# A change to a kernel

A Trainium2 kernel in Tile. Each change is traced through the code before it is run; then its result is given, and at the end why.

## The inputs

From the reference program:

~~~python
D_MODEL = 1024
BATCH = 1
SEQ = 2048
DEPTH = 1
DEC_BATCH = 1
DEC_SEQ = 32
PAST_LEN = 2048
CHUNK = 64
W_A = D_MODEL // 4
W_B = D_MODEL // 4
W_C = D_MODEL // 4
W_D = D_MODEL // 4
MIX_WIDTH = W_A + W_B + W_C + W_D
POOL_WINDOWS = (2, 4, 8, 16)
N_POOL = 4
POOL_GW = W_A // N_POOL
POOL_HIST = 15
H_B = 4
DH_B = W_B // H_B
BAND_CHUNKS = 8
ATTN_WINDOW = BAND_CHUNKS * CHUNK
REL_CLIP = 256
H_C = 4
DK_C = W_C // H_C
DV_C = W_C // H_C
CONV_W = 4
QKV_C = 3 * W_C
H_D = 4
DK_D = W_D // (2 * H_D)
DV_D = W_D // H_D
WK_D = H_D * DK_D
GLA_RANK = 16
GLA_GATE_NORM = 16.0
D_FF = 4 * D_MODEL
EPS = 1e-6
NEG_INF = -1e30
PROJ_SIZES = (W_A, 3 * W_B, QKV_C, W_C, H_C, H_C, WK_D, WK_D, W_D, W_D, GLA_RANK)
IN_COLS = W_A + 3 * W_B + QKV_C + W_C + 2 * H_C + 2 * WK_D + 2 * W_D + GLA_RANK
kernel_name = 'hybrid_streaming_encoder_step'
_drawn_inputs = setup_inputs
def setup_inputs(seed: int = 0) -> dict:
    key = jax.random.key(seed)
    ks = jax.random.split(key, 32)
    f32 = jnp.float32
    def nrm(i, shape, scale):
        return scale * jax.random.normal(ks[i], shape, f32)
    l_b = min(ATTN_WINDOW, PAST_LEN)
    dt = jnp.exp(jax.random.uniform(ks[20], (DEPTH, H_C), f32, math.log(1e-3), math.log(1e-1)))
    return {
        'x_prompt': nrm(0, (BATCH, SEQ, D_MODEL), 1.0),
        'x_sample': nrm(1, (DEC_BATCH, DEC_SEQ, D_MODEL), 1.0),
        'cache_pool': nrm(2, (DEPTH, DEC_BATCH, POOL_HIST, W_A), 1.0),
        'cache_attn_k': nrm(3, (DEPTH, DEC_BATCH, H_B, l_b, DH_B), 1.0),
        'cache_attn_v': nrm(4, (DEPTH, DEC_BATCH, H_B, l_b, DH_B), 1.0),
        'state_conv': nrm(5, (DEPTH, DEC_BATCH, CONV_W - 1, QKV_C), 1.0),
        'state_delta': nrm(6, (DEPTH, DEC_BATCH, H_C, DK_C, DV_C), DK_C ** -0.5),
        'state_gla': nrm(7, (DEPTH, DEC_BATCH, H_D, DK_D, DV_D), 1.0),
        'attn_norm_g': 1.0 + nrm(8, (DEPTH, D_MODEL), 0.05),
        'w_in': nrm(9, (DEPTH, D_MODEL, IN_COLS), D_MODEL ** -0.5),
        'pool_w': nrm(10, (DEPTH, N_POOL, POOL_GW, POOL_GW), POOL_GW ** -0.5),
        'pool_scale': 1.0 + nrm(11, (DEPTH, W_A), 0.1),
        'rel_bias': nrm(12, (DEPTH, H_B, 2 * REL_CLIP + 1), 0.5),
        'conv_w': nrm(13, (DEPTH, CONV_W, QKV_C), CONV_W ** -0.5),
        'a_log': jnp.log(jax.random.uniform(ks[14], (DEPTH, H_C), f32, 1.0, 16.0)),
        'dt_bias': dt + jnp.log(-jnp.expm1(-dt)),
        'delta_norm_g': 1.0 + nrm(15, (DEPTH, DV_C), 0.05),
        'gla_w_gk': nrm(16, (DEPTH, GLA_RANK, WK_D), GLA_RANK ** -0.5),
        'gla_b_gk': nrm(17, (DEPTH, WK_D), 0.1),
        'gla_norm_g': 1.0 + nrm(18, (DEPTH, DV_D), 0.05),
        'w_out': nrm(19, (DEPTH, MIX_WIDTH, D_MODEL), MIX_WIDTH ** -0.5),
        'mlp_norm_g': 1.0 + nrm(21, (DEPTH, D_MODEL), 0.05),
        'w_up': nrm(22, (DEPTH, D_MODEL, D_FF), D_MODEL ** -0.5),
        'w_down': nrm(23, (DEPTH, D_FF, D_MODEL), 0.5 * D_FF ** -0.5),
        'final_norm_g': 1.0 + nrm(24, (D_MODEL,), 0.05),
    }
def setup_inputs(seed=0):
    import zlib
    import numpy as np
    out = dict(_drawn_inputs(seed))
    spreads = {}
    factors = {'rel_bias': 3.312,
     'delta_norm_g': 4.427,
     'gla_norm_g': 4.211,
     'pool_scale': 2.687,
     'mlp_norm_g': 3.393}
    for name, (base, spread) in spreads.items():
        noise = np.random.default_rng([zlib.crc32(name.encode()), seed]).standard_normal(out[name].shape)
        drawn = base * np.exp(spread * noise) if base else spread * noise
        out[name] = jnp.asarray(drawn.astype(out[name].dtype))
    for name, factor in factors.items():
        out[name] = (out[name] * factor).astype(out[name].dtype)
    return out
~~~

## The kernel

This version passes the check below. Parts that the changes do not touch are left out, as marked.

~~~python
import math
from contextlib import ExitStack
import numpy as np
import concourse.bass as bass
import concourse.tile as tile
from concourse import mybir
F32 = mybir.dt.float32
F32R = mybir.dt.float32r
BF16 = mybir.dt.bfloat16
U8 = mybir.dt.uint8
AF = mybir.ActivationFunctionType
ALU = mybir.AluOpType
AX = mybir.AxisListType
PSUM = bass.MemoryType.PSUM
DRAM = bass.MemoryType.DRAM
P = 128
D = 1024
SEQ = 2048
NS = 32
NBLK = 4
# ... lines 21 to 31 left out
def _consts():
# ... lines 33 to 50 left out
    put("inv16", 1.0 / np.minimum(win[:, :, None], np.arange(1, 17)[None, None, :]))
    put("chunk", (p[:, None] // 64) == np.arange(2)[None, :])
    put("hm", (p[:, None] // 32) == np.arange(4)[None, :])
    put("par", ((p[:, None] // 32) % 2) == np.arange(2)[None, :])
# ... lines 55 to 60 stand in the diff
        kw = {} if bufs is None else {"bufs": bufs}
        self.t = pool.tile(shape, F32, name=f"{tag}_{k.uid()}", tag=tag, **kw)
        self.done = set()
        self.last = None
    def mm(self, out, r0, m, lhsT, rhs, bank=0):
        qs = {(bank, q) for q in range(r0 // 32, (r0 + m + 31) // 32)}
        have = qs & self.done
        assert not have or have == qs
        self.done |= qs
        return self.order(self.k.nc.tensor.matmul(out, lhsT, rhs, start=not have, stop=True, skip_group_check=True))
    def tr(self, out, src, n):
        return self.order(self.k.nc.tensor.transpose(out, src, self.k.c["ident"][:n, :n]))
    def order(self, ins):
        if self.last is not None:
            self.k.tc.add_manual_dep(
                ins.ins, self.last.ins.name,
                mybir.DependencyInfo(mybir.DependencyClass.NoSync, mybir.DependencyReason.DATA),
                reason="order in a bank")
        self.last = ins
        return ins
def bc(ap, shape):
    return ap.broadcast_to(shape)
class K:
    def __init__(self, tc, a):
        self.tc, self.nc, self.a = tc, tc.nc, a
        self.n = 0
# ... lines 87 to 93 stand in the diff
        return self.n
    def spawn(self, gen, must=True):
        w = next(gen, None)
        if w is not None:
            self.jobs.append([gen, w, must])
    def tick(self):
        for j in list(self.jobs):
            j[1] -= 1
            if j[1] <= 0:
                w = next(j[0], None)
                if w is None:
                    self.jobs.remove(j)
                else:
                    j[1] = w
    def drain(self, all=False):
        while any(j[2] or all for j in self.jobs):
            self.tick()
    def store(self, dst, src, wait=2, key=None):
        self.todo[key] = self.todo.get(key, 0) + 1
        def later():
            yield wait
            self.nc.scalar.dma_start(dst, src)
            self.todo[key] -= 1
        self.spawn(later())
    def ready(self, *keys):
        return all(k in self.done and not self.todo.get(k) for k in keys)
    def setup(self, ctx):
        nc, tc, a = self.nc, self.tc, self.a
        nc.scalar.preload_act_table_set("natural_log_exp_and_others")
        cp = ctx.enter_context(tc.tile_pool(name="cst", bufs=1))
        self.cp = cp
        self.dp = ctx.enter_context(tc.tile_pool(name="dram", bufs=1, space=DRAM))
        self.x2d = self.dp.tile([SEQ + NS, D], F32, name="x2d", tag="x2d")
# ... lines 127 to 131 left out
        self.c = {n: c[:, lo:hi] for n, (lo, hi) in _C.items() if hi <= NKEEP}
# ... lines 133 to 139 left out
        self.ld = pool("ld", 4)
# ... lines 141 to 174 left out
    def bias(self):
        nc, a = self.nc, self.a
        bd = self.dp.tile([4, P, 768], F32, name="bd", tag="bd")
        nb = self.nb
        for h in range(4):
            ex, ec = self.sgt(), self.sgt()
            nc.sync.dma_start(ex[:, 0:384], bc(a["rel_bias"][h:h + 1, 0:384], [P, 384]))
            yield 3
            nc.gpsimd.tensor_scalar(ex[:, 0:384], ex[:, 0:384], -1.0, None, ALU.mult)
            nc.gpsimd.tensor_copy(ec[:, 0:384], bc(ex[:, 0:1], [P, 384]))
# ... lines 185 to 190 left out
        for h in range(4):
            src = flat[h, 127:127 + 767 * P].rearrange("(p n) -> p n", n=767)[:, 0:640]
            nc.sync.dma_start(nb[:, h], src)
        nc.gpsimd.memset(nb[0:64, :, 576:640], BIG)
        nc.gpsimd.memset(nb[64:128, :, 0:64], BIG)
        self.done.add("st")
    def rstd(self, x, n):
        nc = self.nc
        j = self.sgt(528).bitcast(BF16)[:, 0:D]
        s = self.nk.tile([P, 1], F32, name="ss", tag="ss", bufs=4)
# ... lines 201 to 204 left out
    def split(self, hi, lo, src, scale=None, eng=None):
        nc = self.nc
        if scale is None:
            nc.scalar.copy(hi, src)
            (eng or nc.vector).tensor_tensor(lo, src, hi.bitcast(F32), ALU.subtract)
        else:
            nc.scalar.activation(hi, src, AF.Copy, scale=scale)
            nc.vector.scalar_tensor_tensor(lo, src, scale, hi.bitcast(F32), ALU.mult, ALU.subtract)
    def wtile(self):
        return self.wt.tile([P, 4 * 280], F32R, name="wt", tag="wt")
    def wdma(self, src, ncols):
        out = []
        for q in range(2):
            raw = self.ld.tile([P, 4 * 280], F32, name="ldt", tag="ld")[:, 0:4 * ncols]
# ... lines 219 to 244 stand in the diff
        w = sum(ns)
        for k2 in range(4):
            ps = PT(self, pool, [P, 512], tag)
# ... lines 248 to 253 left out
            for kk in range(2):
                k = 2 * k2 + kk
                self.split(dst[:, k, 0, o:o + w], dst[:, k, 1, o:o + w], ps.t[:, kk * w:kk * w + w], g[:, k:k + 1])
            yield 0.5 * len(ns)
    def xrows(self, b, u):
        if u == 0:
            xs = [self.ld.tile([P, 4 * 280], F32, name="xt", tag="ld")[:, 0:D] for _ in range(2)]
# ... lines 261 to 263 left out
        for z, x in enumerate(xs):
            self.nc.sync.dma_start(x, self.a["x_prompt_t"][2 * b + u][:, 4 * z:4 * z + 4, :])
        return xs
    def xnorm(self, b, xs, n):
        nc = self.nc
        add = nc.vector
        acc = None
        for x in xs:
            for z in range(0, 4, 2):
                sq = self.sgt()[:, 0:2 * n].rearrange("p (k n) -> p k n", k=2)
                nc.scalar.activation(sq, x[:, z:z + 2], AF.Square)
                if acc is None:
                    acc = sq
                else:
                    add.tensor_tensor(acc, acc, sq, ALU.add)
        f = acc[:, 0]
        add.tensor_tensor(f, f, acc[:, 1], ALU.add)
        yield 4
        ps = self.aux()
        ps.mm(ps.t[:, 0:n], 0, P, self.c["ones"], f)
        nc.scalar.activation(f, ps.t[:, 0:n], AF.Ln, bias=self.eps, scale=1.0 / D)
        nc.scalar.activation(f, f, AF.Exp, scale=-0.5)
        for x in xs:
            if b:
                nc.gpsimd.tensor_tensor(x, x, bc(f.unsqueeze(1), [P, 4, n]), ALU.mult)
            else:
                for z in range(4):
                    nc.vector.tensor_tensor(x[:, z], x[:, z], f, ALU.mult)
    def xsplit(self, xs, o, n):
        hT = self.hT.rearrange("p (k z n) -> p k z n", k=8, z=2)
        for k in range(8):
            self.split(hT[:, k, 0, o:o + n], hT[:, k, 1, o:o + n], xs[k // 4][:, k % 4], self.ag[:, k:k + 1])
    def gemm_fm(self, w, ct, hT, b, odd, halves):
        cs = slice(128 * ct, 128 * ct + 128)
        if b:
            ps = PT(self, self.pg, [P, 512], "g")
            for ts in (slice(0, 256), slice(256, 512)) if halves else (slice(0, 512),):
                for k in range(8):
                    hi, lo = w[k]
# ... lines 303 to 312 stand in the diff
            pt = [(S, S.t[:, 0:256], 0), (S, S.t[:, 512:800], 1)]
        else:
            pt = [(q, q.t[:, 0:w], 0) for w, q in ((256, PT(self, self.pg, [P, 512], "g")), (288, PT(self, self.pg, [P, 512], "g")))]
        for z, (q, t, bank) in enumerate(pt):
            ts = slice(256 * z, 256 + 288 * z)
            for k in range(8):
                hi, lo = w[k]
# ... lines 320 to 327 stand in the diff
        ps = PT(self, self.pg, [P, 512], "g")
        for k in range(8):
            hi, lo = w[k]
# ... lines 331 to 336 stand in the diff
            return self.wk.tile([P, 48], F32, name="sgs", tag="sgs", bufs=8)[:, 0:min(w, 48)]
        return self.wk.tile([P, 528], F32, name="sg", tag="sg", bufs=self.nsg)[:, 0:w]
    def aux(self):
        return PT(self, self.pa, [P, 512], "a")
    def spill_fm(self, seg, b, idx, src, n, key):
# ... lines 342 to 344 left out
        self.store(dst, src.rearrange("p (t w) -> p t w", w=w), key=(key, seg, b))
    def spill_tm(self, seg, t, idx, src, m, key):
        self.store(self.tmd[seg][t, 0:m, idx, :], src, key=(key, seg, t // 4))
# ... lines 348 to 364 stand in the diff
        nc.gpsimd.tensor_tensor(acc, acc, e, ALU.mult)
        return acc
    def l2(self, seg, b, x, ct, n):
        nc = self.nc
        sq = self.sgt(n=n)[:, :n]
        nc.scalar.activation(sq, x, AF.Square)
        yield 4
        ps = self.aux()
        ps.mm(ps.t[:, :n], 0, P, self.c["bones"], sq)
        nc.scalar.activation(sq, ps.t[:, :n], AF.Ln, bias=self.eps)
        nc.scalar.activation(sq, sq, AF.Exp, scale=-0.5)
        nc.vector.scalar_tensor_tensor(x, x, 0.125 if ct < 2 else 1.0, sq, ALU.mult, ALU.mult)
        self.spill_fm(seg, b, 6 + ct, x, n, "c")
    def silu_tm(self, ps, g, m):
        nc = self.nc
        t = self.sgt()
        x, e = t[:m, 0:256], t[:m, 256:512]
        nc.scalar.activation(e, ps, AF.Exp, scale=-1.0)
        nc.vector.tensor_tensor(x.rearrange("p (h d) -> p h d", d=64), ps.rearrange("p (h d) -> p h d", d=64),
                                bc(g[:m].unsqueeze(1), [m, 4, 64]), ALU.mult)
# ... lines 385 to 388 left out
    def stage_in(self, b):
        nc, a = self.nc, self.a
# ... lines 391 to 397 stand in the diff
            raws = self.wdma(src[0], 256)
            self.xnext2 = self.xrows(0, 1)
            xs = self.tl.tile([P, D], F32, name="x0", tag="lc", bufs=1)[:, 0:8 * NS].rearrange("p (k n) -> p k n", k=8)
            xs = [xs[:, 0:4], xs[:, 4:8]]
            for z in range(2):
                nc.sync.dma_start(xs[z], a["x_sample_t"][:, 4 * z:4 * z + 4])
# ... lines 404 to 410 stand in the diff
                next(g)
        ws = {0: self.wnext}
        for seg, n in segs:
            abl[seg] = self.res.tile([P, max(1, n // 128), 24], F32, name="abl", tag=f"abl{seg}")
            tail[seg] = self.res.tile([P, 6, 3], F32, name="tail", tag=f"tail{seg}", bufs=2)
        ptail[0] = self.z3 if b == 0 else self.tail
        if b == 0:
            hist, hc = self.sgt(), (self.sgt(), self.sgt())
            nc.sync.dma_start(hist[0:15, 0:256], a["cache_pool"])
            for z in range(2):
                nc.sync.dma_start(hc[z][0:3, 0:384], a["state_conv"][:, 384 * z:384 * z + 384])
            ptail[1] = self.res.tile([P, 6, 3], F32, name="stail", tag="tail1", bufs=2)
            uh = self.res.tile([P, 2, 16], F32, name="uhs", tag="uh", bufs=2)
            def history():
                yield 1
                ps = self.aux()
                for q in range(2):
                    ps.tr(ps.t[:, 16 * q:16 * q + 15], hist[0:15, 128 * q:128 * q + 128], 15)
# ... lines 429 to 434 left out
        def sink_c(piece):
            def f(seg, n, ct, pieces):
                c6 = 2 * (piece - 3) + ct
                x = self.conv(pieces, n, c6, ptail[seg], tail[seg])
# ... lines 439 to 448 left out
        def sink_u(seg, n, ct, pieces):
            for ps, o, m in pieces:
                nc.scalar.copy(ua[seg][:, ct, 16 + o:16 + o + m], ps[:, :m])
        def sink_fm(idx, scales, key):
            def f(seg, n, ct, pieces):
                x = self.sgt(n=n)[:, :n]
                for ps, o, m in pieces:
                    if scales[ct] is None:
                        nc.vector.tensor_copy(x[:, o:o + m], ps[:, :m])
                    else:
                        nc.scalar.mul(x[:, o:o + m], ps[:, :m], scales[ct])
                self.spill_fm(seg, b, idx + ct, x, n, key)
            return f
        def sink_tm(idx, eng, key):
            def f(seg, i, t, m, ps):
                x = self.sgt()[:m, 0:256]
                (nc.scalar.copy if eng else nc.vector.tensor_copy)(x, ps[:m, 0:256])
                self.spill_tm(seg, t, idx, x, m, key)
            return f
        sinks = {("fm", 3): sink_c(3), ("fm", 4): sink_c(4), ("fm", 5): sink_c(5), ("zab", 0): sink_z,
                 ("tm", 0): sink_tm(0, 1, "a"), ("fm", 1): sink_fm(2, (-0.125, -0.125), "a"), ("fm", 2): sink_fm(4, (None, None), "a"),
                 ("tm", 1): sink_tm(2, 0, "g"), ("tm", 2): sink_g, ("fm", 6): sink_fm(12, (32 ** -0.5, None), "g"), ("fm", 0): sink_u}
        nfm = 0
        last = len(order) - 1
        ends = {m: max(order.index(k) for k in ks) for m, ks in (("z", [("zab", 0)]), ("a", [("tm", 0), ("fm", 1), ("fm", 2)]),
                                                                ("g", [("tm", 1), ("tm", 2), ("fm", 6)]))}
# ... lines 475 to 481 stand in the diff
                    norms = [self.xnorm(b + 1, self.xnext, 256)]
                    self.spawn(norms[0])
                elif z == last:
# ... lines 485 to 491 stand in the diff
                    ua[seg] = self.res.tile([P, 2, 16 + n], F32, name="ua", tag=f"ua{seg}")
                    if seg == 1:
# ... lines 494 to 498 left out
            if key[0] == "fm":
                gs = []
                for ct in range(2):
                    nfm += 1
                    gs.append(self.gemm_fm(w, ct, hT, b, nfm % 2 and ("a", 0, 0) not in self.done, z == 0))
                if z == 0:
                    for g in gs:
                        if b == 0 and g is gs[1]:
                            for n in norms:
# ... lines 508 to 525 stand in the diff
                                    pass
                                self.xsplit((self.xnext, self.xnext2)[i - 2], (0, 256)[i - 2], 256)
            for mark, e in ends.items():
                if z == e:
                    for seg, n in segs:
                        self.done.add((mark, seg, b))
            if key[0] == "zab":
                self.tail = tail[0]
                for seg, n in segs:
                    self.decay(seg, b, abl[seg], n)
                    self.spawn(self.gla_pre(seg, b, abl[seg], n))
                def pre_jobs():
                    while any(self.todo.get(("c", seg, b)) for seg, _ in segs):
                        yield 1
                    yield from self.delta_pre(b)
                self.spawn(pre_jobs())
            if key == ("fm", 0):
                for seg, n in segs:
                    if seg == 0 and b + 1 < NBLK:
                        self.uh = self.res.tile([P, 2, 16], F32, name="uh", tag="uh", bufs=2)
                        nc.vector.tensor_copy(self.uh, ua[0][:, :, n:n + 16])
                    self.spawn(self.pool_mix(seg, b, ua[seg], n, seg == 0 and b == 0), False)
        for seg, n in segs:
            if seg == 1:
                self.spawn(self.rows_out(ua[1], tail[1], n, a["o_pool_s"], a["o_conv_s"]), False)
            elif b == NBLK - 1:
                self.spawn(self.rows_out(ua[0], tail[0], n, a["o_pool_p"], a["o_conv_p"]), False)
    def pool_mix(self, seg, b, ua, n, first):
# ... lines 554 to 556 left out
        for q in range(2):
            u = ua[:, q]
            s2 = self.sgt(w=528, n=n)
            s4 = self.sgt(w=528, n=n)
            g.tensor_tensor(s2[:, 1:L], u[:, 1:L], u[:, 0:L - 1], ALU.add)
            if q == 0:
                g.tensor_tensor(s4[64:, 3:L], s2[64:, 3:L], s2[64:, 1:L - 2], ALU.add)
                g.tensor_copy(s4[:64, 16:L], s2[:64, 16:L])
            else:
                g.tensor_tensor(s4[:, 3:L], s2[:, 3:L], s2[:, 1:L - 2], ALU.add)
                g.tensor_tensor(s2[:, 7:L], s4[:, 7:L], s4[:, 3:L - 4], ALU.add)
                g.tensor_tensor(s4[64:, 16:L], s2[64:, 16:L], s2[64:, 8:L - 8], ALU.add)
# ... lines 569 to 609 left out
        S.done = set()
# ... lines 611 to 624 left out
        return self.wk.tile([P, 256], F32, name="sqo", tag="sqo", bufs=3)
# ... lines 626 to 685 left out
        ps = self.aux()
# ... lines 687 to 692 left out
    def decay(self, seg, b, z, n):
# ... lines 694 to 697 left out
        g, be, e = t[:m, :, 0:4], t[:m, :, 4:8], t[:m, :, 8:12]
# ... lines 699 to 708 left out
        v.reciprocal(be, e)
        self.gb[seg][b] = (g, be, t[:, :, 16:20])
    def delta_pre(self, b):
        nc = self.nc
        v, wk, C = nc.vector, self.dk, self.c
# ... lines 714 to 718 left out
        def load(seg, T, t, m, cs, nch):
            c = self.tl.tile([P, 6, P], F32, name="lc", tag="lc", bufs=1, padded_shape=[P, 8, P])
            nc.sync.dma_start(c[:, :, :m], self.fmd[seg][T, :, 6:12, 0:m])
            return c
        def sums(seg, T, t, m, cs, nch):
            g = self.gb[seg][b][0][:, t]
            gt = wk.tile([P, 4, P], F32, name="gt", tag="gt")
            nc.gpsimd.tensor_tensor(gt[:m, :, :m], bc(g.unsqueeze(2), [m, 4, m]), bc(C["triu"][:m, :m].unsqueeze(1), [m, 4, m]), ALU.mult)
            return gt
        nxt = sums(*ent[0])
        c = load(*ent[0])
        yield 1
        for z, (seg, T, t, m, cs, nch) in enumerate(ent):
            chs = [slice(64 * q, 64 * q + cs) for q in range(nch)]
            g, be, egl = (x[:, t] for x in self.gb[seg][b])
# ... lines 734 to 741 left out
            dec = wk.tile([P, 4, 64], F32, name="dec", tag="dec")
            for q, ch in enumerate(chs):
                v.tensor_tensor(dec[ch, :, :cs], pbv[ch, :, 64 * q:64 * q + cs], bc(G[ch].unsqueeze(2), [cs, 4, cs]), ALU.subtract)
            eg = wk.tile([P, 2, P], F32, name="eg", tag="eg")
            for rr in range(2):
                nc.scalar.activation(eg[64 * rr:64 * rr + 64, :, :m], pbv[64 * rr:64 * rr + 64, rr::2, :m], AF.Exp)
            v.scalar_tensor_tensor(dec[:m, :, :cs], dec[:m, :, :cs], 0.0, bc(C["maskT"][:m, :cs].unsqueeze(1), [m, 4, cs]), ALU.min, ALU.add)
# ... lines 749 to 755 stand in the diff
            self.store(self.fmd[seg][T, :, 15:19, 0:m], qke[:, :, :m], key=("d", seg, b))
            if z + 1 < len(ent):
                nxt = sums(*ent[z + 1])
            yield 1
            kvq = wk.tile([P, 3, 4, 64], F32, name="kvq", tag="kvq", padded_shape=[P, 4, 4, 64])
            at = wk.tile([P, 4, 64], F32, name="at", **({"tag": "at", "bufs": 4} if seg == 0 else {"tag": "U"}))
            if cs < 64:
                v.memset(kvq[:m, 2], 0.0)
            for rr in range(2):
# ... lines 765 to 773 left out
                v.tensor_tensor(kvq[:m, 2, rr::2, :cs], pv[:m, 0, :, :cs], dec[:m, rr::2, :cs], ALU.mult)
                v.tensor_tensor(at[:m, rr::2, :cs], pv[:m, 1, :, :cs], db[:m, rr::2, :cs], ALU.mult)
                if rr == 0:
                    v.tensor_tensor(kvq[:m, 0], h4(pq.t[:m, 256:512]), bc(dec[:m, :, cs - 1:cs], [m, 4, 64]), ALU.mult)
                else:
                    nc.scalar.copy(kvq[:m, 1], h4(pq.t[:m, 256:512]))
            self.store(self.tmd[seg][T, 0:m, 4:7, :], kvq[:m].rearrange("p x h j -> p x (h j)"), key=("d", seg, b))
# ... lines 781 to 784 left out
            ats.append(at)
            if z + 1 < len(ent):
                c = load(*ent[z + 1])
            yield 1
        f2 = lambda x: x.rearrange("p i l -> p (i l)")
        B = self.tl.tile([P, 32, 32], F32, name="B", tag="lc", bufs=1)
# ... lines 791 to 794 left out
        tp = wk.tile([P, 256], F32, name="tp", tag="db")
# ... lines 796 to 817 left out
        for z, (seg, T, t, m, cs, nch) in enumerate(ent):
            U = wk.tile([P, 4, 64], F32, name="U", tag="U")
# ... lines 820 to 840 left out
        for seg in {e[0] for e in ent}:
            self.done.add(("d", seg, b))
    def load_delta(self, seg, t, n):
# ... lines 844 to 846 left out
        tk = self.tl.tile([P, 5, 4, 64], F32, name="ltk", tag="ltk")
# ... lines 848 to 850 left out
    def delta(self, seg, tiles, nch, cs):
        nxt = self.load_delta(seg, tiles[0], nch * cs)
        yield
        for t in tiles:
            cur = nxt
            if t != tiles[-1]:
                nxt = self.load_delta(seg, t + 1, nch * cs)
            yield from self.delta_tile(seg, t, nch, cs, *cur)
    def delta_tile(self, seg, t, nch, cs, qke, tk):
# ... lines 860 to 862 left out
        v, wk = nc.vector, self.dc
        qe, ke = qke[:, 0:2], qke[:, 2:4]
        kd, vt, qk, U = (tk[:, z] for z in range(4))
        be, egl = (x[:, t % 4] for x in self.gb[seg][t // 4][1:3])
# ... lines 867 to 942 left out
        wk = self.gk
# ... lines 944 to 988 left out
    def gla(self, seg, tiles, nch, cs):
        nc = self.nc
        st = self.sg[seg]
        v, wk, C = nc.vector, self.gk, self.c
# ... lines 993 to 1055 left out
        for seg in range(2):
# ... lines 1057 to 1077 left out
        ps = self.aux()
# ... lines 1079 to 1093 left out
        ps = self.aux()
# ... lines 1095 to 1106 left out
    def out_proj(self, groups):
        nc, a = self.nc, self.a
        free = [self.hT[:, 2048 * z:2048 * z + 2048].rearrange("p (k z n) -> p k z n", k=8, z=2) for z in range(4)]
        queue = [t for g in groups for t in g]
        place = {}
        def load():
            if not queue or queue[0] < 16 and not free:
                return
            t = queue[0]
            m, seg, q, _, _ = self.out_tile(t)
            if not self.ready(*(("mix", seg, q, kt) for kt in (0, 2, 4, 6))) or self.todo.get(("mix", seg, q)):
                return
            queue.pop(0)
            y = self.ld.tile([P, 4 * 280], F32, name="yt", tag="ld")
            yv = y[:, 0:8 * m].rearrange("p (k w) -> p k w", k=8)
            nc.sync.dma_start(yv, self.mixd[seg][q, :, :, 0:m])
            h = free.pop(0) if t < 16 else self.hT[:, 8192:].rearrange("p (k z n) -> p k z n", k=8, z=2)
            self.split(h[:, :, 0, 0:m], h[:, :, 1, 0:m], yv)
            place[t] = h
        def xload(q, t):
            m, seg, _, src, _ = self.out_tile(t)
            xr = self.xr.tile([P, 256], F32, name="xr", tag="xr")
            nc.sync.dma_start(xr[:m], src[:, 256 * q:256 * q + 256])
            return xr
        parts = [(g, q) for z, g in enumerate(groups) for q in (range(4), range(3, -1, -1))[z % 2]]
        units = [(z, t) for z, (g, q) in enumerate(parts) for t in g]
        new = lambda z: not z or parts[z][1] != parts[z - 1][1]
        wn = self.wload(a["w_o"][0], 256)
        for _ in groups[0]:
            load()
        nxt = xload(parts[0][1], units[0][1])
        for n, (z, t) in enumerate(units):
            g, q = parts[z]
            while t not in place:
                load()
                if t not in place:
                    yield 1.3
            if t == g[0] and new(z):
                w = wn
                ahead = next((y for y in range(z + 1, len(parts)) if new(y)), None)
                self.last_part = ahead is None
                wn = None if ahead is None else self.wload(a["w_o"][parts[ahead][1]], 256)
            xr = nxt
            if n + 1 < len(units):
# ... lines 1151 to 1171 stand in the diff
                if not work:
                    continue
                live = True
# ... lines 1175 to 1178 left out
                st[1] += (2.6 if w is None else w) * rate
                while st[1] >= 1.0 and work:
                    st[1] -= 1.0
                    if next(g, g) is g:
                        work.pop(0)
                        if not work or not work[0][0]():
                            break
# ... lines 1186 to 1189 left out
    def phase1(self):
        nc, tc, a = self.nc, self.tc, self.a
        self.right = ExitStack()
        pool = lambda n, b: self.right.enter_context(tc.tile_pool(name=n, bufs=b, side="right"))
        big, self.xr = pool("big", 1), pool("xr", 2)
        hT = big.tile([P, 8 * 2 * 544], F32R, name="hT", tag="hT")
        self.hT = hT
        with ExitStack() as ctx:
            pool = lambda n, b, **kw: ctx.enter_context(tc.tile_pool(name=n, bufs=b, **kw))
# ... lines 1199 to 1210 left out
            self.fmd = [self.dp.tile([nt, P, 19, w], F32, name=f"fmd{q}", tag=f"fmd{q}") for q, (nt, w) in enumerate(((16, P), (1, NS)))]
            self.tmd = [self.dp.tile([nt, w, 8, 256], F32, name=f"tmd{q}", tag=f"tmd{q}") for q, (nt, w) in enumerate(((16, P), (1, NS)))]
            self.mixd = [self.dp.tile([nt, P, 8, w], F32, name=f"mixd{q}", tag=f"mixd{q}") for q, (nt, w) in enumerate(((16, P), (1, NS)))]
# ... lines 1214 to 1217 left out
            def fill():
                for b in range(NBLK):
                    for z, w in enumerate(self.stage_in(b)):
# ... lines 1221 to 1225 left out
                yield from self.out_proj([[0, 1, 2, 3, 16], range(4, 8), range(8, 12), range(12, 15), [15]])
            def sample_delta():
                yield from self.delta(1, [0], 1, 32)
                self.delta_out(1, a["o_delta_s"])
# ... lines 1230 to 1245 stand in the diff
            self.delta_out(0, a["o_delta_p"])
            self.gla_out(0, a["o_gla_p"])
    def mlp_prep(self, blk, hT, pool, tag, psum, ptag, acc=None):
        nc = self.nc
        rows = self.mlp_rows(blk)
        def rows_in(g0):
            xs = []
            for z, (r, m) in list(enumerate(rows))[g0:g0 + 2]:
                x = pool.tile([P, 4 * 280], F32, name="xp", tag=tag)[:, 0:D]
                if acc is None:
                    nc.sync.dma_start(x[:m], self.x2d[r:r + m])
                    src = x
                else:
                    src = acc[z]
                s = self.rstd(src[:m], m)
                if acc is None and z % 2:
                    nc.gpsimd.tensor_scalar(x[:m], src[:m], s[:m], None, ALU.mult)
                else:
                    nc.vector.tensor_scalar(x[:m], src[:m], s[:m], None, ALU.mult)
                xs.append(x)
# ... lines 1266 to 1268 left out
        for g0 in range(0, len(rows), 2):
# ... lines 1270 to 1272 left out
            yield from self.xtrans(xs, [m for _, m in rows[g0:g0 + 2]], hT, 128 * g0, self.mg, psum, ptag)
    def mlp_rows(self, blk):
        return [(1024 * blk + 128 * i, 128) for i in range(8)] + ([(SEQ, NS)] if blk else [])
    def mlp_acc(self, blk, acc):
        for i, (r, m) in enumerate(self.mlp_rows(blk)):
            x = (self.ac if m == 128 else self.ac8).tile([P, D], F32, name="acc", tag=f"acc{i}")
            if m == 128:
                self.nc.sync.dma_start(x[:m], self.x2d[r:r + m])
            acc.append(x)
            yield
    def final(self, x, r, m):
        nc, a = self.nc, self.a
        s = self.rstd(x[:m], m)
        nc.vector.scalar_tensor_tensor(x[:m], x[:m], s[:m], self.fg[:m], ALU.mult, ALU.mult)
        self.store(a["o_y_p"][r:r + m] if r < SEQ else a["o_y_s"], x[:m], 5 if r < SEQ // 2 else 1)
    def phase2(self):
        nc, tc, a = self.nc, self.tc, self.a
        with ExitStack() as ctx:
            pool = lambda n, b, **kw: ctx.enter_context(tc.tile_pool(name=n, bufs=b, **kw))
# ... lines 1292 to 1297 left out
            def weights(src, shape):
                raw = self.ld.tile([P, 4 * 280], F32, name="wur", tag="ld")[:, 0:D]
                hi, lo = wtile(), wtile()
                view = (lambda x: x.rearrange("p (k f) -> p k f", k=8)) if shape else (lambda x: x)
                nc.sync.dma_start(view(raw), src)
                self.split(hi, lo, raw)
                return view(hi), view(lo)
# ... lines 1305 to 1309 left out
            hT = self.h2.tile([P, 8, 2, 1056], F32R, name="h2T", tag="h2T")
            with tc.tile_pool(name="xp", bufs=3, **early) as xp, tc.tile_pool(name="pt", bufs=4, space=PSUM) as pt:
                acc = []
                load = self.mlp_acc(0, acc)
                prep = self.mlp_prep(0, hT, xp, "xp", pt, "t", acc)
                first = []
# ... lines 1316 to 1326 stand in the diff
            self.right.close()
            self.fg = pool("fgp", 1).tile([P, D], F32, name="fg", tag="fg")
            nc.sync.dma_start(self.fg, bc(a["final_g"], [P, D]))
# ... lines 1330 to 1335 left out
            def mlp_up(f, hT, ntok):
                hi, lo = first.pop() if first else weights(a["w_up"][f], True)
                self.tick()
# ... lines 1339 to 1341 left out
                for ch in range(nch):
                    ts = slice(cw * ch, cw * ch + cw)
                    ps = PT(self, pu, [P, 512], "u")
                    for k in range(8):
                        ps.mm(ps.t[:, :cw], 0, P, hi[:, k], hT[:, k, 0, ts])
                        ps.mm(ps.t[:, :cw], 0, P, hi[:, k], hT[:, k, 1, ts])
                        ps.mm(ps.t[:, :cw], 0, P, lo[:, k], hT[:, k, 0, ts])
# ... lines 1349 to 1351 left out
                    n = min(ts.stop, 1024) - ts.start
                    hi_, lo_ = u[:, ts], u[:, 1088 + ts.start:1088 + ts.start + n]
                    nc.scalar.copy(hi_, rr[:, :cw])
# ... lines 1355 to 1358 left out
            def mlp_down(f2, us, acc, rows, side=None):
                ws = [weights(a["w_down"][128 * f:128 * f + 128], False) for f in (2 * f2, 2 * f2 + 1)]
                for i, (row, m) in enumerate(rows):
                    ts = slice(128 * i, 128 * i + m)
                    for half in range(2):
                        cs = slice(512 * half, 512 * half + 512)
                        ps = PT(self, pdn, [P, 512], "d")
                        x = acc[i][:m, cs]
# ... lines 1367 to 1380 left out
                        else:
                            nc.vector.tensor_tensor(x, x, p, ALU.add)
                        self.tick()
                        if side is not None:
                            next(side, None)
                    if f2 == 15:
                        if m != 128:
                            self.fold(acc[i], row, m, pdn)
                        self.final(acc[i], row, m)
            for blk in range(2):
                rows = self.mlp_rows(blk)
                ntok = sum(m for _, m in rows)
                side = None
                us = None
                for f2 in range(17):
                    nxt = [mlp_up(f, hT, ntok) for f in (2 * f2, 2 * f2 + 1)] if f2 < 16 else None
                    if f2 == 15 and blk == 0:
                        hT = self.h2.tile([P, 8, 2, 1056], F32R, name="h2T", tag="h2T")
                        side = self.mlp_prep(1, hT, self.ld, "ld", pu, "u")
                        next(side)
                    if f2 == 1 and blk:
                        self.drain(True)
                        acc = []
                        for _ in self.mlp_acc(1, acc):
                            pass
                    if us is not None:
                        mlp_down(f2 - 1, us, acc, rows, side)
                    us = nxt
                for _ in side or ():
                    pass
            self.drain(True)
    def fold(self, x, row, m, pool):
        nc = self.nc
        res = self.ld.tile([P, 4 * 280], F32, name="rs", tag="ld")[:, 0:D]
        nc.sync.dma_start(res[:m], self.x2d[row:row + m])
        for half in range(2):
            cs = slice(512 * half, 512 * half + 512)
            ps = PT(self, pool, [P, 512], "d")
            ps.mm(ps.t[:m], 0, m, self.c["fold"][:2 * m, :m], x[:2 * m, cs])
# ... lines 1420 to 1426 stand in the diff
        k.phase2()
OUTS = [("o_y_p", (SEQ, D)), ("o_y_s", (NS, D)), ("o_pool_p", (15, 256)), ("o_k_p", (4, 512, 64)), ("o_v_p", (4, 512, 64)),
# ... lines 1429 to 1432 left out
def layout(inputs):
# ... lines 1434 to 1437 left out
    fm = [w[:, 0:256], w[:, 256:512], w[:, 512:768], w[:, 1024:1280], w[:, 1280:1536], w[:, 1536:1792], w[:, 2056:2312]]
    tm = [w[:, 768:1024], w[:, 2312:2568], w[:, 2568:2824]]
    return {
# ... lines 1441 to 1448 left out
        "w_fm": np.stack([tiles(c) for c in fm]), "w_tm": np.stack([tiles(c) for c in tm]),
# ... lines 1450 to 1457 left out
def kernel(**inputs):
    import concourse.bacc as bacc
    from concourse.bass_utils import run_bass_kernel_spmd
# ... lines 1461 to 1469 left out
~~~

## The check

Each version is built for the chip and then run in the instruction-level simulator with its race detector on. The run must end, and the outputs must be finite and agree with the reference within bounds. A version can fail by a data race, a semaphore race, a deadlock, NaN or inf, wrong values, a read of memory that it has not written, or a refusal by the build. The simulator fills memory that was never written with NaN and refuses most reads of bytes that still belong to an earlier tile. Tile gives a tile its slot at its first write; tiles of one tag take their slots in the order in which the code first writes them, while other ready work may be reordered; a deadlock over slots is found when the kernel is built. The race detector takes semaphore waits and drains, with what follows from them, as order. Queue order serves between TensorE's matmuls and transposes, except in the row-tile case below; on another engine it does not order a compute instruction's write after an earlier compute instruction's read, whatever the distance. It also counts as data races, when nothing orders them, two engines on one PSUM bank and 32-partition quadrant, reads included; two matmuls from different row tiles of one tiling mode into one bank and quadrant; and two Pool instructions in which different Q7 cores both read or both write the same 16 partitions, the cores being counted from each operand's start partition. A wait on an engine's compute instruction covers its earlier compute instructions. Most reads of SBUF or PSUM bytes last written under another tensor's name are refused, padding included.

## Change 1, to the kernel above

~~~diff
--- before.py
+++ after.py
@@ -55,6 +55,7 @@
     put("fold", (p[:, None] % 32) == np.arange(32)[None, :])
     return c
 ORDER = [("fm", 3), ("fm", 4), ("fm", 5), ("zab", 0), ("fm", 0), ("tm", 0), ("fm", 1), ("fm", 2), ("tm", 1), ("fm", 6), ("tm", 2)]
+ORDER0 = ORDER
 class PT:
     def __init__(self, k, pool, shape, tag, bufs=None):
         self.k = k
@@ -87,7 +88,6 @@
         self.jobs = []
         self.nsg = 6
         self.todo = {}
-        self.kept = {}
         self.done = set()
     def uid(self):
         self.n += 1
@@ -219,26 +219,16 @@
             self.nc.sync.dma_start(raw, src[:, 4 * q:4 * q + 4, :])
             out.append(raw)
         return out
-    def wload(self, src, ncols, raws=None, keep=None):
+    def wload(self, src, ncols, raws=None):
         out = []
-        again = keep in self.kept
-        if keep is not None and not again:
-            self.kept[keep] = self.dp.tile([2, 2, P, 4 * 280], F32, name=f"wk{keep}", tag=f"wk{keep}")
         for q in range(2):
+            if raws is None:
+                raw = self.ld.tile([P, 4 * 280], F32, name="ldt", tag="ld")[:, 0:4 * ncols]
+                self.nc.sync.dma_start(raw, src[:, 4 * q:4 * q + 4, :])
+            else:
+                raw = raws[q]
             hi, lo = (t[:, 0:4 * ncols] for t in (self.wtile(), self.wtile()))
-            if again:
-                for z, t in enumerate((hi, lo)):
-                    self.nc.gpsimd.dma_start(t, self.kept[keep][q, z, :, 0:4 * ncols])
-            else:
-                if raws is None:
-                    raw = self.ld.tile([P, 4 * 280], F32, name="ldt", tag="ld")[:, 0:4 * ncols]
-                    self.nc.sync.dma_start(raw, src[:, 4 * q:4 * q + 4, :])
-                else:
-                    raw = raws[q]
-                self.split(hi, lo, raw)
-                if keep is not None:
-                    for z, t in enumerate((hi, lo)):
-                        self.store(self.kept[keep][q, z, :, 0:4 * ncols], t.bitcast(F32), 3)
+            self.split(hi, lo, raw)
             out.append((hi.rearrange("p (k n) -> p k n", k=4), lo.rearrange("p (k n) -> p k n", k=4)))
         return [(out[k // 4][0][:, k % 4], out[k // 4][1][:, k % 4]) for k in range(8)]
     def xtrans(self, xs, ns, dst, o, g, pool, tag):
@@ -303,10 +293,10 @@
                     ps.mm(ps.t[:, ts], 0, P, hi[:, cs], hT[:, k, 0, ts])
                     ps.mm(ps.t[:, ts], 0, P, hi[:, cs], hT[:, k, 1, ts])
                     ps.mm(ps.t[:, ts], 0, P, lo[:, cs], hT[:, k, 0, ts])
-                    if k == 3 and not halves:
-                        yield 2.6
+                    if k % 2 and k < 7 and not halves or k == 3 and halves:
+                        yield 1.3
                 if halves and ts.start == 0:
-                    yield 2.6
+                    yield None
             return [(0, 512, [(ps.t, 0, 512)])]
         if odd:
             S = PT(self, self.ps, [P, 1024], "s")
@@ -320,8 +310,12 @@
                 q.mm(t, 0, P, hi[:, cs], hT[:, k, 0, ts], bank=bank)
                 q.mm(t, 0, P, hi[:, cs], hT[:, k, 1, ts], bank=bank)
                 q.mm(t, 0, P, lo[:, cs], hT[:, k, 0, ts], bank=bank)
+                if k == 3:
+                    yield 1.3
             if z == 0:
-                yield 2.7
+                yield 1.3
+                if halves:
+                    yield None
         t0, t1 = pt[0][1], pt[1][1]
         return [(0, 512, [(t0, 0, 256), (t1[:, 0:256], 256, 256)]), (1, NS, [(t1[:, 256:288], 0, NS)])]
     def gemm_tm(self, w, hT, o, m, ncols):
@@ -331,6 +325,8 @@
             ps.mm(ps.t[:m, :ncols], 0, m, hT[:, k, 0, o:o + m], hi)
             ps.mm(ps.t[:m, :ncols], 0, m, hT[:, k, 0, o:o + m], lo)
             ps.mm(ps.t[:m, :ncols], 0, m, hT[:, k, 1, o:o + m], hi)
+            if k == 3:
+                yield 1.3
         return ps.t
     def sgt(self, w=512, n=512):
         if n <= NS:
@@ -348,17 +344,16 @@
     def conv(self, pieces, n, ct, tail, newtail):
         nc = self.nc
         w = self.cw
+        x = self.sgt(w=528, n=n)
+        nc.gpsimd.tensor_copy(x[:, 0:3], tail[:, ct])
+        for ps, o, m in pieces:
+            nc.scalar.copy(x[:, 3 + o:3 + o + m], ps[:, :m])
+        nc.gpsimd.tensor_copy(newtail[:, ct], x[:, n:n + 3])
         acc = self.sgt(n=n)[:, :n]
-        hist = tail[:, ct]
-        for z, (ps, o, m) in enumerate(pieces):
-            nc.vector.tensor_scalar_mul(acc[:, o:o + m], ps[:, :m], w[:, ct, 3:4])
-            for j in (2, 1, 0):
-                s = 3 - j
-                nc.vector.scalar_tensor_tensor(acc[:, o + s:o + m], ps[:, 0:m - s], w[:, ct, j:j + 1], acc[:, o + s:o + m], ALU.mult, ALU.add)
-                nc.vector.scalar_tensor_tensor(acc[:, o:o + s], hist[:, 3 - s:3], w[:, ct, j:j + 1], acc[:, o:o + s], ALU.mult, ALU.add)
-            hist = newtail[:, ct] if z + 1 == len(pieces) else self.wk.tile([P, 3], F32, name="pt3", tag="pt3", bufs=2)
-            nc.vector.tensor_copy(hist, ps[:, m - 3:m])
-        e = self.sgt(n=n)[:, :n]
+        nc.vector.tensor_scalar_mul(acc, x[:, 3:3 + n], w[:, ct, 3:4])
+        for j in (2, 1, 0):
+            nc.vector.scalar_tensor_tensor(acc, x[:, j:j + n], w[:, ct, j:j + 1], acc, ALU.mult, ALU.add)
+        e = x[:, :n]
         nc.scalar.activation(e, acc, AF.Exp, scale=-1.0)
         nc.scalar.activation(e, e, AF.Ln, bias=self.one)
         nc.scalar.activation(e, e, AF.Exp, scale=-1.0)
@@ -391,7 +386,7 @@
         segs = [(0, 512)] + ([(1, NS)] if b == 0 else [])
         ua, abl, tail, ptail = {}, {}, {}, {}
         hT = self.hT.rearrange("p (k z n) -> p k z n", k=8, z=2)
-        order = ORDER
+        order = ORDER0 if b == 0 else ORDER
         src = [a["w_zab"] if k == "zab" else a["w_" + k][z] for k, z in order]
         ncols = lambda z: 280 if order[z][0] == "zab" else 256
         if b == 0:
@@ -404,7 +399,7 @@
             for _ in self.xnorm(0, self.xnext, 256):
                 pass
             self.xsplit(self.xnext, 0, 256)
-            self.wnext = self.wload(src[0], 256, raws, keep=0)
+            self.wnext = self.wload(src[0], 256, raws)
             self.late()
             norms = [self.xnorm(0, self.xnext2, 256), self.xnorm(0, xs, NS)]
             for g in norms:
@@ -475,7 +470,7 @@
         for z, key in enumerate(order):
             w = ws.pop(z)
             if z < last:
-                ws[z + 1] = self.wload(src[z + 1], ncols(z + 1), keep=z + 1)
+                ws[z + 1] = self.wload(src[z + 1], ncols(z + 1))
             if b + 1 < NBLK:
                 if z == last - 1:
                     self.xnext = self.xrows(b + 1, 0)
@@ -485,7 +480,7 @@
                     self.xnext2 = self.xrows(b + 1, 1)
                     norms.append(self.xnorm(b + 1, self.xnext2, 256))
                     self.spawn(norms[1])
-                    self.wnext = self.wload(src[0], 256, keep=0)
+                    self.wnext = self.wload(src[0], 256)
             sink = sinks[key]
             if key == ("fm", 0):
                 for seg, n in segs:
@@ -508,18 +503,23 @@
                                 next(n, None)
                             self.xsplit(self.xnext2, 256, 256)
                             self.xsplit(xs, 512, NS)
-                        yield next(g)
+                        for w_ in g:
+                            if w_ is None:
+                                break
+                            yield w_
+                        yield 1.3
                 for ct in range(2):
                     out = yield from gs[ct]
                     for seg, n, pieces in out:
                         sink(seg, n, ct, pieces)
-                    yield 2.6
+                    yield 1.3
             else:
                 for seg, n in segs[::-1]:
                     for i in range(max(1, n // 128)):
                         m = min(n, 128)
-                        sink(seg, i, 4 * b + i, m, self.gemm_tm(w, hT, 512 * seg + 128 * i, m, ncols(z)))
-                        yield 2.6
+                        ps = yield from self.gemm_tm(w, hT, 512 * seg + 128 * i, m, ncols(z))
+                        sink(seg, i, 4 * b + i, m, ps)
+                        yield 1.3
                         if z == last and b + 1 < NBLK and seg == 0:
                             if i > 1:
                                 for _ in norms[i - 2]:
@@ -749,7 +749,7 @@
             nc.scalar.activation(dec[:m, :, :cs], dec[:m, :, :cs], AF.Exp)
             nc.gpsimd.tensor_copy(egl.rearrange("p (c h) -> p h c", c=2)[:, :, 0:nch], eg[:, :, cs - 1:m:cs])
             db = wk.tile([P, 4, 64], F32, name="db", tag="db")
-            nc.gpsimd.tensor_tensor(db[:m, :, :cs], dec[:m, :, :cs], bc(be.unsqueeze(2), [m, 4, cs]), ALU.mult)
+            v.tensor_tensor(db[:m, :, :cs], dec[:m, :, :cs], bc(be.unsqueeze(2), [m, 4, cs]), ALU.mult)
             qke = wk.tile([P, 4, P], F32, name="qke", tag="qke")
             nc.gpsimd.tensor_tensor(qke[:, 0:2, :m], c[:, 0:2, :m], eg[:, :, :m], ALU.mult)
             nc.gpsimd.tensor_tensor(qke[:, 2:4, :m], c[:, 2:4, :m], eg[:, :, :m], ALU.mult)
@@ -1151,21 +1151,25 @@
                 y, u = units[n + 1]
                 nxt = xload(parts[y][1], u)
             m, seg, _, _, row = self.out_tile(t)
-            ps = self.gemm_tm(w, place[t], 0, m, 256)
+            ps = yield from self.gemm_tm(w, place[t], 0, m, 256)
             nc.vector.tensor_tensor(xr[:m], xr[:m], ps[:m, 0:256], ALU.add)
             self.store(self.x2d[row:row + m, 256 * q:256 * q + 256], xr[:m], 1)
             if z % 4 == 3 and t < 16:
                 free.append(place[t])
             load()
-            yield 2.6
+            yield 1.3
     def drive(self, fill, lanes):
         state = [[list(l), 0.0] for l in lanes]
         live = True
+        tk = 0.0
         while live:
             w = next(fill, None) if fill is not None else None
             if w is None:
                 fill = None
-            self.tick()
+            tk += 2.6 if w is None else w
+            if tk > 2.0:
+                tk = 0.0
+                self.tick()
             live = False
             for st in state:
                 work = st[0]
@@ -1230,16 +1234,16 @@
             def sample_gla():
                 yield from self.gla(1, [0], 1, 32)
                 self.gla_out(1, a["o_gla_s"])
-            U = 128.0
-            LP = 1.0
+            U = 100.0
+            LP = 1.15
             al = [(lambda: self.ready("st", ("a", 1, 0)), self.attn_sample(), 16 / 30)]
             dl = [(lambda: self.ready("st", ("d", 1, 0), ("z", 1, 0)), sample_delta(), 4 / 12)]
             gl = [(lambda: self.ready("st", ("gd", 1, 0), ("g", 1, 0)), sample_gla(), 6 / 12)]
             for b in range(NBLK):
                 ts = list(range(4 * b, 4 * b + 4))
                 al.append((lambda b=b: self.ready(("a", 0, b)), self.attn(ts), 50 / U * (LP if b == NBLK - 1 else 1.0)))
-                dl.append((lambda b=b: self.ready(("d", 0, b), ("z", 0, b)), self.delta(0, ts, 2, 64), 26 / U * (1.2 if b == NBLK - 1 else 1.0)))
-                gl.append((lambda b=b: self.ready(("gd", 0, b), ("g", 0, b)), self.gla(0, ts, 2, 64), 23 / U * (1.2 if b == NBLK - 1 else 1.0)))
+                dl.append((lambda b=b: self.ready(("d", 0, b), ("z", 0, b)), self.delta(0, ts, 2, 64), 26 / U * (1.3 if b == NBLK - 1 else 1.0)))
+                gl.append((lambda b=b: self.ready(("gd", 0, b), ("g", 0, b)), self.gla(0, ts, 2, 64), 23 / U * (1.3 if b == NBLK - 1 else 1.0)))
             self.fill = fill()
             self.drive(self.fill, [dl, al, gl])
             self.drain(True)
@@ -1316,11 +1320,11 @@
                 for z, _ in enumerate(self.fill):
                     if self.last_part and not first:
                         first.append(weights(a["w_up"][0], True))
-                    for _ in range(2):
-                        next(load, None)
-                    for _ in range(1 if z == 1 else 2 if z > 2 else 0):
+                    next(load, None)
+                    if z == 2 or z > 5:
                         next(prep, None)
-                    self.tick()
+                    if z % 2:
+                        self.tick()
                 for _ in prep:
                     self.tick()
                 self.drain(True)
@@ -1420,7 +1424,6 @@
             nc.vector.tensor_tensor(x[:m, cs], res[:m, cs], ps.t[:m], ALU.add)
 def build(tc, a):
     with ExitStack() as ctx:
-        ctx.enter_context(tc.manual_schedule(engines={mybir.EngineType.PE, mybir.EngineType.SP}))
         k = K(tc, a)
         k.setup(ctx)
         k.phase1()
~~~

### Trace

1. The diff, in order.
   - `ORDER0 = ORDER` is an alias, used in `stage_in`.
   - `self.kept` goes, and with it the DRAM tags `wk0..`. `wload` always loads raw weights into tag `ld` and splits them into tag `wt`.
   - `gemm_fm` and `gemm_tm` yield more often. `gemm_tm` becomes a generator, and both callers use `yield from`.
   - `conv` copies PSUM into an `sg` tile `x`, convolves from there, and reuses `x` as `e`.
   - The `z == 0` first halves are driven until a `None`.
   - `db` moves from Pool to the Vector engine.
   - `drive` ticks after more than 2.0 units. The rates change to U 100, LP 1.15 and 1.3.
   - The phase 2 fill loop is re-paced.
   - `manual_schedule` for PE and SP goes.

2. `wload`. With raws absent, each q takes one `ld` slot (bufs 4), a DMA and a split. Is a slot needed twice at a block's end?
   - At `z == last - 1` the order is `wload(src[last])` with two slots, then `xrows(b+1, 0)` with two. At `z == last`, `wload(src[0])` takes two.
   - If `xrows(.., 1)` draws elsewhere (its lines are left out), `wload(src[0])` takes the slots of `src[last]`, whose raws were read by splits already written.
   - The next `wload(src[1])` takes slots of `xnext`, last read by `xsplit` at i = 2, or of the raws of `src[0]`, read by their splits, all earlier in the code.
   - The ring closes on the printed lines.
   - The removed gpsimd reads and the delayed stores to `kept` go together. No reader of `kept` remains, and `keep` is gone from all callers.

3. `gemm_fm`, b > 0, halves.
   - First pass, ts 0:256: it yields 1.3 at k = 3, and after k = 7 it yields `None`. The consumer breaks; `gs` still holds the generator, so it is not closed.
   - Second pass, ts 256:512: `done` already holds the quadrants, so start is False. The first pass's start cleared the bits of the whole bank, and by the Trainium skill's PSUM page a matmul without the flag overwrites where the bit is clear. Columns 256:512 are therefore overwritten at k = 0 and added to afterwards.

4. `gemm_fm`, b = 0, z = 0 of the order.
   - It yields 1.3 at k = 3, 1.3 after z = 0, then `None`. After z = 1 it returns both pieces.
   - With halves False there is no `None`, so `yield from` never hands `drive` a `None` that would drop `fill`.
   - Between the first halves, `xsplit(self.xnext2, 256, 256)` is written before the second `z` reads columns 256 and up.

5. `gemm_tm`. The return value is `ps.t`, and `yield from` hands it to `sink` and to `out_proj`.
   - At the last key, i = 2 triggers `xsplit(.., 0, 256)` and i = 3 triggers `xsplit(.., 256, 256)`. Matmuls for token tiles 0 and 1, then 2 and 3, are already written. Overwriting `hT` is thus a tracked write after read.

6. `conv`, n = 512.
   - `x` is 528 wide. Columns 0:3 come from `tail`. With pieces (0, 256) and (256, 256), columns 3:259 and 259:515 come from PSUM through ScalarE, which may read PSUM.
   - `newtail` reads 512:515. The taps read `x[:, j:j+512]` for j = 2, 1, 0, at most column 513. Tap 3 reads 3:515. All of this is written.
   - `e = x[:, :512]` is written after the taps. The tail copy reads 512:515, which does not overlap.
   - With n = 32, `sgs` is 48 wide and the highest column is 34.
   - Pool touches SBUF only, with both operands of its copies from partition 0, so each core stays on its own partitions.
   - The arithmetic matches the removed form: column t uses x[t+3]·w3 + x[t+2]·w2 and so on.
   - Two `sg` tiles per call are used, as before, first written in the order x, acc.

7. Is `ptail[1]` written before the first `conv` of segment 1? `history` waits one tick. Before the first sink the fill yields 1.3 seven times: three per first half, then one in the second half of ct 0. Ticks fall on the second, fourth and sixth. The job has run by then.

8. `db` on the Vector engine: `dec` and `be` are both SBUF from partition 0, with the same dtype. A plain legal `tensor_tensor`; Tile's dependencies now name the Vector engine.

9. `drive`: with `fill` None, 2.6 is added each trip and ticks every time. With 1.3 it ticks every second trip, so delayed stores still go out. A group of `out_proj` costs 2.6 per unit as before.

10. Pacing across the phase boundary. `drive` ends when the lanes do, and phase 2 then loads acc rows 0..7 from `x2d`. Are tiles 4..7 stored by then?
    - One block of `stage_in` is 7 × 10.4 + 4 × 10.4 = 114.4 units. Groups 0 and 1 need 36 units × 2.6 = 93.6 after the fourth block.
    - Taking 23 and 26 as the step counts per block, the last gla lane starts about 5 after its last mark (two ticks of stores) and takes 100 / 1.3 = 77. The delta lane waits for `delta_pre`.
    - So the lanes end near 82 or somewhat later. The loop then loads one row per 1.3 units, row 7 at about +10, while tile 7 is done at 93.6 plus one tick.
    - This is close. The generators' step counts and the body of `fill` are left out, so it cannot be settled. The halved `next(load)` offsets the doubled number of yields.

11. A second crossing: `fill` may stop inside `gemm_tm` at k = 3 with a `PT` from `self.pg` open when phase 1's pools close. The pool's opening line is left out. `w`, from `self.wt`, already crosses that border in the code before the change, so the fill's pools can outlive phase 1, but the lines shown do not say so for `pg`.

12. Phase 2 prep: at z = 2 acc has three entries, enough for rows 0 and 1. At z = 6 it has seven. About 64 fill yields remain from groups 2 to 4, so all eight rows load before `for _ in prep`.

13. `manual_schedule` removed. Could PE reorder within a bank? `order` adds a dependency from each matmul of a `PT` to the one before, so start and accumulate stay in sequence. Slots of one tag are still first written in code order. Engine semaphores are generated by Tile in either mode.

14. Weighing. No printed line shows a certain fault: conv's columns, the open half groups and the slot ring all close. The riskiest new access is the acc load of `x2d` rows 512 to 1023 in step 10, with the suspended `PT` of step 11 next. The one-load-per-yield pacing matches the finer yields and holds the load back, though its margin is not fully visible. The forecast is that the version passes, with unwritten `x2d` rows as the main danger.

Verdict before the run: it passes the check (chance of passing: 66 in 100).

### Result

The version produced NaN or inf.

~~~text
NonfiniteError: x2d_61 has 32768 nan elements, 25%
~~~

## Trying a fix

Step 10 names this fault: 32768 NaN elements are 128 × 256, one quarter of a 128 × 1024 `acc` load from `x2d`, a column part not yet stored. The repair gates each load on its four issued stores, and `prep` on loaded rows; another fixed pace would remain guesswork.

~~~diff
--- before.py
+++ after.py
@@ -1154,5 +1154,6 @@
             ps = yield from self.gemm_tm(w, place[t], 0, m, 256)
             nc.vector.tensor_tensor(xr[:m], xr[:m], ps[:m, 0:256], ALU.add)
-            self.store(self.x2d[row:row + m, 256 * q:256 * q + 256], xr[:m], 1)
+            self.store(self.x2d[row:row + m, 256 * q:256 * q + 256], xr[:m], 1, key=("x2", row, q))
+            self.done.add(("x2", row, q))
             if z % 4 == 3 and t < 16:
                 free.append(place[t])
@@ -1280,4 +1281,6 @@
     def mlp_acc(self, blk, acc):
         for i, (r, m) in enumerate(self.mlp_rows(blk)):
+            while m == 128 and not self.ready(*(("x2", r, q) for q in range(4))):
+                yield
             x = (self.ac if m == 128 else self.ac8).tile([P, D], F32, name="acc", tag=f"acc{i}")
             if m == 128:
@@ -1322,8 +1325,11 @@
                         first.append(weights(a["w_up"][0], True))
                     next(load, None)
-                    if z == 2 or z > 5:
+                    if len(acc) == 8:
                         next(prep, None)
                     if z % 2:
                         self.tick()
+                while len(acc) < 8:
+                    next(load, None)
+                    self.tick()
                 for _ in prep:
                     self.tick()
~~~

Each `acc` load is now written only after the four stores of its rows, so Tile can order it behind them. `prep` starts with all eight rows present, and the added loop supplies any left when the fill ends. For block 1, `drain(True)` comes first, so the new wait cannot spin. The risks are a left-out row numbering in `out_tile` that differs from 128 per tile, and a second fault hidden by the NaN; both look small. Chance of passing: 85 in 100.

The patched version passed the check.

The run bears out that block 0's `acc` loads outran the stores; the patched version was not run on a chip. The patch cures the order itself. Waiting for `len(acc) == 8` holds `prep` back more than its first rows need, giving up its start at `z == 2` and the overlap with later loads. That gate and the added loop were not tested alone. Slower lane rates in `phase1` could restore a margin but would not tie a load to its stores.

## Why change 1 failed

The decisive rule comes from the code: deferred stores and later loads are tied only by the order in which the generators write them. A read of `x2d` written before its store has nothing to wait for. Before the change, on step 10's assumed counts, 128/1.2 + 5 = 112 came after 93.6, which protected the same lines. A chip would be harmed too: the load would fetch stale DRAM.

The trace in hindsight. Step 10 found the place and the right hazard, then failed to read its own figures. It wrote "row 7 at about +10, while tile 7 is done at 93.6 plus one tick", with lanes ending near 82: that is 92 against more than 93.6, a load before its store. It answered "This is close" and left it open.

Comparing the old rates would have shown the loss: U/1.2 with 128 gives 107, U/1.3 with 100 gives 77, thirty units less slack.

Step 14 said the one-load-per-yield pacing "holds the load back". It does not: one row per 1.3 equals the old two rows per 2.6, so nothing made up for the lost slack. "Or somewhat later" rested on step counts that are not printed, and nothing in step 10 shows that the lanes end late enough.

The suspended `PT` of step 11 is not what the message names; the patched version keeps those yields, and the run shows no fault there.

To carry over. When a change retunes the rates that decide how far one generator has run before a phase ends, compare the write position of each deferred store with that of the load that reads it, in old and new numbers; a margin that comes out negative is a finding, not a close call.
